# A change to a kernel

A Trainium2 kernel in raw Bass. Each change is traced through the code before it is run; then its result is given, and at the end why.

## The inputs

From the reference program:

~~~python
D_MODEL = 1024
BATCH = 1
SEQ = 256
DEPTH = 2
N_EVEN = (DEPTH + 1) // 2
N_ODD = DEPTH // 2
N_SUB = 3
RMS_EPS = 1e-6
FFN_RES = 0.5
D_FF = ((8 * D_MODEL // 3 + 127) // 128) * 128
POOL_WINDOWS = (2, 4, 8, 16)
POOL_GROUPS = len(POOL_WINDOWS)
POOL_DIM = D_MODEL // 2
POOL_GROUP_DIM = POOL_DIM // POOL_GROUPS
D_SSM = D_MODEL
SSD_HEADDIM = 64
SSD_HEADS = D_SSM // SSD_HEADDIM
SSD_GROUPS = 2
D_STATE = 128
CONV_K = 4
CONV_DIM = D_SSM + 2 * SSD_GROUPS * D_STATE
SSD_CHUNK = 128
IN_AB = POOL_DIM + D_SSM + CONV_DIM + SSD_HEADS
OUT_AB = POOL_DIM + D_SSM
MLA_HEADS = 16
QK_NOPE = 64
QK_ROPE = 32
V_DIM = 64
Q_LORA = 768
KV_LORA = 256
IN_MLA = Q_LORA + KV_LORA + QK_ROPE
ROPE_THETA = 10000.0
Q_BLOCK = 128
DEPTH_2 = 1
MEM_LEN = 256
HEAD_DIM = 64
N_HEADS = D_MODEL // HEAD_DIM
N_KV_GROUPS = 4
HEADS_PER_GROUP = N_HEADS // N_KV_GROUPS
CMP_BLOCK = 32
CMP_STRIDE = 16
SEL_BLOCK = 64
SEL_TOP_N = 16
WINDOW = 512
SEL_Q_CHUNK = 16
CONV_CH = D_MODEL
CONV_WIDTH = 31
def setup_inputs(seed=0):
    out = dict(first_inputs(seed))
    for name, value in second_inputs(seed + 1).items():
        if name != "x":
            out[name + "_2"] = value
    return out
def setup_inputs(seed=0):
    import zlib
    import numpy as np
    out = dict(_drawn_inputs(seed))
    spreads = {}
    factors = {'pool_scale': 6.117,
     'ssd_conv_b': 7.591,
     'ssd_d': 8.0,
     'ssd_norm_g': 4.305,
     'mla_q_norm_g': 8.0,
     'mla_kv_norm_g': 8.0,
     'norm_mix_g_2': 6.385,
     'conv_dw_b_2': 11.392,
     'conv_ln_g_2': 23.351,
     'conv_ln_b_2': 21.917,
     'cmp_pos_2': 3.568,
     'norm_x_g_2': 168.146,
     'norm_ffn_g_2': 11.502,
     'final_norm_g_2': 22.836}
    for name, (base, spread) in spreads.items():
        noise = np.random.default_rng([zlib.crc32(name.encode()), seed]).standard_normal(out[name].shape)
        drawn = base * np.exp(spread * noise) if base else spread * noise
        out[name] = __import__('jax').numpy.asarray(drawn.astype(out[name].dtype))
    for name, factor in factors.items():
        out[name] = (out[name] * factor).astype(out[name].dtype)
    return out
~~~

## The kernel

This version passes the check below. Parts that the changes do not touch are left out, as marked.

~~~python
from contextlib import ExitStack
import math
import numpy as np
import concourse.bass as bass
from concourse import mybir
F32 = mybir.dt.float32
F32R = mybir.dt.float32r
I32 = mybir.dt.int32
ALU = mybir.AluOpType
ACT = mybir.ActivationFunctionType
AX = mybir.AxisListType.X
P = 128
D = 1024
L = 256
QT = L // P
KT = D // P
FF = 2816
FT = FF // P
FG = FT // 2
EPS = 1e-6
NEG = -1e30
BLK = 1024
RING = 6
MODC = 512
N_MOD = 2 * 9 * D // MODC
HEADS = 16
# ... lines 27 to 41 left out
SML, NSML = offsets(SMALL)
# ... lines 43 to 45 left out
def build(nc, a):
    n_stream = N_BLOCKS
    ctx = ExitStack()
    with ctx:
        def sb(name, shape, dt=F32):
            return ctx.enter_context(nc.sbuf_tensor(name, shape, dt))
        def sem(name):
            return ctx.enter_context(nc.semaphore(name))
# ... lines 54 to 56 left out
            def up(self, by=1):
                self.n += by
                return by
# ... lines 60 to 68 left out
        g_lo = sb("g_lo", [P, 2, L], F32R)
        cols = sb("cols", [P, NCOL])
        small = sb("small", [P, NSML])
        cst = sb("cst", [P, NCST])
        modc = sb("modc", [P, 144])
        sg = sb("sg", [P, 8])
        grow = sb("grow", [P, D])
        cb = sb("cb", [P, KT, 32])
        biasc = sb("biasc", [P, QT, 16, HEADS])
# ... lines 78 to 84 stand in the diff
        def col(name, i=0, n=1):
            return cols[:, COL[name][0] + i:COL[name][0] + i + n]
        def cs(name, lo=0, hi=None, rows=P):
            s, e = CST[name]
            return cst[0:rows, s + lo:(e if hi is None else s + hi)]
        def sm(name, lo=0, hi=None, rows=slice(0, P)):
            s, e = SML[name]
            return small[rows, s + lo:(e if hi is None else s + hi)]
        def ar(at, *shape, parts=slice(0, P)):
            n = int(np.prod(shape))
            assert at + n <= AW, (at, shape)
            v = arena[parts, at:at + n]
# ... lines 97 to 99 left out
                return v.rearrange("p (a b c) -> p a b c", b=shape[1], c=shape[2])
            return v
        ident = cs("ident")
# ... lines 103 to 109 stand in the diff
        diag_made, row_summed, row_kept = sem("gate_diagonal_made"), sem("gate_row_summed"), sem("gate_row_kept")
# ... lines 111 to 116 stand in the diff
        def split_hi(act, h):
            s = h % RING
            act.wait_ge(landed[s], 16 * (h // RING + 1))
            if h >= RING:
                act.wait_ge(used, h - (RING - 1))
            E.activation(w_hi[:, s, :], raw[:, s, :], ACT.Copy).then_inc(hi_done, 1)
        def split_lo(dve, h):
            s = h % RING
# ... lines 125 to 128 left out
        def next_split():
# ... lines 130 to 134 left out
            def _(act):
                split_hi(act, h)
            @block.vector
            def _(dve):
                split_lo(dve, h)
            for work in meanwhile:
                work()
        owed = [0]
        def pay_splits():
            while owed[0]:
                owed[0] -= 1
                next_split()
# ... lines 147 to 152 stand in the diff
                    sp.wait_ge(lo_done, i * RING + (s - RING + 1))
                    sp.dma_start(raw[:, s, :], a["stream"][bass.ds(i * RING + s, 1), :, :]
                                 .rearrange("a p n -> p (a n)")).then_inc(landed[s], 16)
            for h in range(n_stream // RING * RING, n_stream):
                sp.wait_ge(lo_done, h - RING + 1)
                sp.dma_start(raw[:, h % RING, :], a["stream"][h, :, :]).then_inc(landed[h % RING], 16)
        oh = ar(0, 512, parts=slice(0, 33))
        ohd = ar(512, 512, parts=slice(0, 32))
        relx = ar(1024, 16, parts=slice(0, 33))
        @block.gpsimd
        def _(pool):
# ... lines 164 to 191 stand in the diff
            dve.wait_ge(mod_used, c * 2 + 2)
            if not first:
                dve.wait_ge(mod_cols, c)
            VE.tensor_copy(modp, ps[6][:, :]).then_inc(mod_kept, 1)
        def mod_turn(pe, c, first=False):
            pe.wait_ge(mod_kept, c + 1)
            if not first:
                pe.wait_ge(mod_added, c)
            for j in range(4):
                last = TE.matmul(ps[7][:, j:j + 1], modp[:, j * P:(j + 1) * P], cs("sel"), start=True, stop=True)
            last.then_inc(mod_cols, 1)
        def mod_add(dve, c):
            dve.wait_ge(mod_cols, c + 1)
            sl = slice(c * 4, c * 4 + 4) if isinstance(c, int) else bass.ds(c * 4, 4)
            bl = slice(COL["mod_b"][0] + c * 4, COL["mod_b"][0] + c * 4 + 4) if isinstance(c, int) \
                else bass.ds(c * 4 + COL["mod_b"][0], 4)
# ... lines 208 to 215 stand in the diff
        def _(dve):
            dve.wait_ge(A.sem, A.n)
            VE.tensor_copy(cb[:, :, :], st[:, 0:8].unsqueeze(2).to_broadcast([P, KT, 32])).then_inc(V.sem, V.up())
        def bias_tables():
            @block.tensor
            def _(pe):
                pe.wait_ge(V.sem, V.n)
                pe.wait_ge(G.sem, G.n)
                pe.wait_ge(inputs.sem, inputs.n)
                TE.matmul(ps[0][0:16, :], relx, oh, start=True, stop=True).then_inc(T.sem, T.up())
                for q in range(QT):
# ... lines 227 to 263 stand in the diff
                    dve.wait_ge(first_in.sem, first_in.n)
                mod_keep(dve, c, first=c == 0)
            @block.tensor
            def _(pe):
                mod_turn(pe, c, first=c == 0)
# ... lines 269 to 307 stand in the diff
                @block.scalar
                def _(act):
                    act.wait_ge(V.sem, V.n)
                    act.wait_ge(A.sem, A.n)
                    for q in range(QT):
                        for s, (b, e) in enumerate(segs):
                            E.activation(dst(q)[:, b:e], src(q)[:, b:e], ACT.Square,
                                           accum_out=st[:, q * n + s:q * n + s + 1]).then_inc(A.sem, A.up())
                @block.vector
                def _(dve):
                    dve.wait_ge(A.sem, A.n)
                    for q in range(QT):
                        for s, (b, e) in enumerate(segs):
                            i = q * n + s
                            VE.tensor_scalar(st[:, 8 + i:9 + i], st[:, i:i + 1], 1.0 / (e - b), EPS,
                                               ALU.mult, ALU.add).then_inc(V.sem, V.up())
                @block.gpsimd
                def _(pool):
                    pool.wait_ge(V.sem, V.n)
                    GE.tensor_tensor(st[:, 16:16 + 2 * n], st[:, 8:8 + 2 * n],
                                       st[:, 60:61].to_broadcast([P, 2 * n]), ALU.pow).then_inc(G.sem, G.up())
                @block.vector
                def _(dve):
                    dve.wait_ge(G.sem, G.n)
                    for q in range(QT):
                        for s, (b, e) in enumerate(segs):
                            i = q * n + s
                            VE.tensor_scalar(dst(q)[:, b:e], src(q)[:, b:e], st[:, 16 + i:17 + i], None, ALU.mult).then_inc(V.sem, V.up())
                        for f in range(2):
                            src_ready[q, f] = V.n
                src = dst
            def pair_slot(kt):
                return (tmp if kt < 4 else act_s)[:, (kt // 2) % 2, :]
            entry = (V.n, A.n)
# ... lines 342 to 345 left out
            def transpose_tile(kt):
                @block.tensor
                def _(pe):
                    if kt == 0:
                        pe.wait_ge(A.sem, entry[1])
                    prior = kt - 2
                    if kt >= 4 and prior % 2 == 0:
                        pe.wait_ge(V.sem, emptied[prior])
                    if kt >= 4 and prior % 2 == 1:
                        pe.wait_ge(A.sem, emptied[prior])
                    for q in range(QT):
                        pe.wait_ge(V.sem, src_ready[q, kt // 4])
                        last = TE.transpose(bank_of(kt)[:, q * P:(q + 1) * P], src(q)[:, kt * P:(kt + 1) * P], ident)
                    last.then_inc(T.sem, T.up())
                turned_at[kt] = T.n
            def empty_tile(kt):
                bank, slot = bank_of(kt)[:, 0:L], pair_slot(kt)[:, (kt % 2) * L:(kt % 2 + 1) * L]
                if kt % 2 == 0:
                    @block.vector
                    def _(dve):
                        dve.wait_ge(T.sem, turned_at[kt])
                        dve.wait_ge(A.sem, entry[1])
                        if scale is None:
                            VE.tensor_copy(slot, bank).then_inc(V.sem, V.up())
                        elif shift is None:
                            VE.tensor_scalar(slot, bank, scale(kt), None, ALU.mult).then_inc(V.sem, V.up())
                        else:
                            VE.tensor_scalar(slot, bank, scale(kt), shift(kt), ALU.mult, ALU.add).then_inc(V.sem, V.up())
                    emptied[kt] = V.n
                else:
                    @block.scalar
                    def _(act):
                        act.wait_ge(T.sem, turned_at[kt])
                        act.wait_ge(V.sem, entry[0])
                        if scale is None:
                            E.activation(slot, bank, ACT.Copy).then_inc(A.sem, A.up())
                        elif shift is None:
                            E.activation(slot, bank, ACT.Copy, scale=scale(kt)).then_inc(A.sem, A.up())
                        else:
                            E.activation(slot, bank, ACT.Identity, scale=scale(kt), bias=shift(kt)).then_inc(A.sem, A.up())
# ... lines 386 to 390 left out
                def _(act):
                    act.wait_ge(V.sem, emptied[kt])
                    act.wait_ge(A.sem, emptied[kt + 1])
                    E.activation(hi2, src2, ACT.Copy).then_inc(A.sem, A.up())
# ... lines 395 to 400 left out
                def _(dve):
                    dve.wait_ge(A.sem, hi_step[kt])
                    VE.tensor_tensor(lo2, src2, hi2.bitcast(F32), ALU.subtract).then_inc(V.sem, V.up())
# ... lines 404 to 417 left out
            def _(act):
                act.wait_ge(V.sem, V.n)
                act.wait_ge(T.sem, T.n)
                act.wait_ge(used, blocks["pe"])
                E.activation(t_hi[:, kt:kt + n, :].rearrange("p a b -> p (a b)"), src, ACT.Copy).then_inc(A.sem, A.up())
            @block.vector
            def _(dve):
                dve.wait_ge(A.sem, A.n)
                VE.tensor_tensor(t_lo[:, kt:kt + n, :].rearrange("p a b -> p (a b)"), src,
                                   t_hi[:, kt:kt + n, :].rearrange("p a b -> p (a b)").bitcast(F32), ALU.subtract).then_inc(V.sem, V.up())
# ... lines 428 to 459 left out
        def rows_product(n_kt, width, kt0=0, kind=None, put_off=False, chained=False):
# ... lines 461 to 507 left out
                    def _(pe):
                        gate_products(pe)
                    @block.scalar
                    def _(act):
                        gate_keep(act, kind)
# ... lines 513 to 536 left out
            def _(act):
                act.wait_ge(T.sem, T.n)
                act.wait_ge(used, blocks["pe"])
                act.wait_ge(V.sem, V.n)
                E.activation(tmp[0:n, 0, 0:L], bank[0:n, 0:L], ACT.Copy).then_inc(A.sem, A.up())
# ... lines 542 to 556 left out
            def _(pe):
                pe.wait_ge(A.sem, A.n)
                for q in range(QT):
                    last = TE.transpose(bank[:, q * n:(q + 1) * n], tmp[0:n, 0, q * P:(q + 1) * P], ident[0:n, 0:n])
                last.then_inc(T.sem, T.up())
# ... lines 562 to 593 left out
        def mod_first(c):
# ... lines 595 to 601 left out
        def ffn(call, n_mod, mod0, residual):
# ... lines 603 to 609 left out
            def pe_body(pe, i, first, last_body, mod):
# ... lines 611 to 631 left out
                if last_body:
                    for q in range(QT):
                        qs = slice(q * P, (q + 1) * P)
                        for t in range(2):
# ... lines 636 to 639 left out
                            for f in range(2):
                                fs = slice(f * 512, (f + 1) * 512)
# ... lines 642 to 651 left out
                for t in range(2):
# ... lines 653 to 655 left out
                    for q in range(QT):
                        qs = slice(q * P, (q + 1) * P)
                        for f in range(2):
                            fs = slice(f * 512, (f + 1) * 512)
# ... lines 660 to 687 left out
            def act_body(act, i, static, mod, more):
# ... lines 689 to 722 left out
            def emit(lo, hi, mod_of):
                loop = hi - lo > 1
                @block.tensor
                def _(pe):
# ... lines 727 to 729 left out
                    if loop:
                        with pe.Fori(lo, hi) as i:
                            pe_body(pe, i, False, False, mod_of(i))
                    else:
                        pe_body(pe, lo, lo == 0, lo == FG - 1, mod_of(lo))
                @block.scalar
                def _(act):
                    if loop:
                        with act.Fori(lo, hi) as i:
                            act_body(act, i, False, mod_of(i), True)
                    else:
                        m = mod_of(lo)
                        act_body(act, lo, True, m, m is not None and lo + 1 < n_mod)
                @block.vector
                def _(dve):
                    if loop:
                        with dve.Fori(lo, hi) as i:
                            dve_body(dve, i, False, mod_of(i))
                    else:
                        dve_body(dve, lo, True, mod_of(lo))
# ... lines 750 to 779 left out
        def add_residual(kind):
            for q in range(QT):
                @block.vector
                def _(dve):
# ... lines 784 to 795 left out
                    for f in range(2):
                        fs = slice(f * 512, (f + 1) * 512)
                        if kind is not None:
                            dve.wait_ge(V.sem, V.n - 1)
                            VE.tensor_tensor(x[:, q, fs], x[:, q, fs], product[:, f, :], ALU.add).then_inc(V.sem, V.up())
# ... lines 801 to 808 stand in the diff
                def _(dve):
                    dve.wait_ge(T.sem, T.n)
                    dve.wait_ge(used, blocks["pe"])
                    dve.wait_ge(A.sem, A.n)
                    dve.wait_ge(mod_added, (max(sh, sc) + 8) // 4)
# ... lines 814 to 826 stand in the diff
        xc = ar(3108, 12, L)
        up = ar(6180, 4, 272)
        zt = ar(7268, QT, D)
        xdt, xde = ar(0, QT, D), ar(2048, D)
# ... lines 831 to 835 left out
        flat = {id(v): ar(s0 + 32 * k, 32) for k, v in enumerate((dtr, dtm, dte, dtu, dtv, adt, acs, eacs))}
# ... lines 837 to 841 left out
        def _(pool):
            pool.wait_ge(T.sem, T.n)
            pool.wait_ge(used, blocks["pe"])
            GE.memset(xb[:, :, 0:3], 0.0).then_inc(G.sem, G.up())
            GE.memset(up[:, :, 0:16], 0.0).then_inc(G.sem, G.up())
        def step_sizes():
            narrow_turn(16, ps[7])
            @block.vector
            def _(dve):
                dve.wait_ge(T.sem, T.n)
                dve.wait_ge(used, blocks["pe"])
                for q in range(QT):
                    VE.tensor_tensor(dtr[:, q, :], ps[7][:, q * 16:(q + 1) * 16], rowv[:, 0:16], ALU.add).then_inc(V.sem, V.up())
# ... lines 855 to 860 left out
            def _(act):
                act.wait_ge(V.sem, V.n)
                E.activation(dte, dtu, ACT.Exp).then_inc(A.sem, A.up())
                E.activation(alog, rowv[:, 16:32], ACT.Exp).then_inc(A.sem, A.up())
            @block.vector
            def _(dve):
                dve.wait_ge(A.sem, A.n)
                VE.tensor_scalar(dtu, dte, 1.0, None, ALU.add).then_inc(V.sem, V.up())
            @block.scalar
            def _(act):
                act.wait_ge(V.sem, V.n)
                E.activation(dtv, dtu, ACT.Ln).then_inc(A.sem, A.up())
# ... lines 873 to 887 left out
        def evac_xbc(pair, bank):
            dst = xb[:, 2 * pair:2 * pair + 2, 3:259] if pair < 6 else up[:, 2 * pair - 12:2 * pair - 10, 16:272]
            @block.scalar
            def _(act):
                act.wait_ge(T.sem, T.n)
                act.wait_ge(used, blocks["pe"])
                act.wait_ge(V.sem, V.n)
                E.activation(dst, bank[:, :].rearrange("p (a b) -> p a b", b=L), ACT.Copy).then_inc(A.sem, A.up())
# ... lines 896 to 898 left out
            def _(dve):
                dve.wait_ge(A.sem, A.n)
                dve.wait_ge(G.sem, G.n)
                for k in range(4):
                    for tl in (2 * pair, 2 * pair + 1):
# ... lines 904 to 906 left out
                        else:
                            VE.scalar_tensor_tensor(out=xc[:, tl, :], in0=xb[:, tl, k:k + L],
                                                      scalar=col("conv_w", 12 * k + tl), in1=xc[:, tl, :],
                                                      op0=ALU.mult, op1=ALU.add).then_inc(V.sem, V.up())
# ... lines 911 to 913 left out
            def _(act):
                act.wait_ge(V.sem, V.n)
                E.activation(xc[:, 2 * pair:2 * pair + 2, :], xc[:, 2 * pair:2 * pair + 2, :], ACT.Silu).then_inc(A.sem, A.up())
# ... lines 917 to 923 left out
        def window_step():
# ... lines 925 to 927 left out
            def _(dve):
                if step == 0:
                    dve.wait_ge(A.sem, A.n)
                    dve.wait_ge(G.sem, G.n)
                if step < 7:
                    dve.wait_ge(V.sem, V.n)
                for g, win in enumerate(windows):
# ... lines 935 to 937 left out
                    if step < 4 and w_ < win:
                        cur = up[:, g, :] if step == 0 else win_buf[g][1 - step % 2]
                        VE.tensor_tensor(win_buf[g][step % 2][:, 2 * w_:272], cur[:, 2 * w_:272],
                                           cur[:, w_:272 - w_], ALU.add).then_inc(V.sem, V.up())
                    elif step == 4:
                        VE.tensor_scalar(out[:, 16:272], total[:, 16:272], 1.0 / win, None, ALU.mult).then_inc(V.sem, V.up())
                    elif step == 5:
# ... lines 945 to 950 stand in the diff
        while win_at[0] < 7:
            window_step()
# ... lines 953 to 957 left out
        def _(pe):
            pe.wait_ge(V.sem, V.n)
            for c in range(QT):
# ... lines 961 to 966 stand in the diff
        @block.vector
        def _(dve):
# ... lines 969 to 974 left out
            for g in range(4):
                VE.tensor_scalar(tmp[:, g // 2, (g % 2) * L:(g % 2 + 1) * L],
                                   ps[4 + g // 2][:, (g % 2) * L:(g % 2 + 1) * L], col("pool_scale", g), None, ALU.mult).then_inc(V.sem, V.up())
# ... lines 978 to 996 left out
                def _(act):
                    act.wait_ge(V.sem, V.n)
                    E.activation(dend, dend, ACT.Exp).then_inc(A.sem, A.up())
                    E.activation(eacs, acs, ACT.Exp).then_inc(A.sem, A.up())
            if n % 2 == 0 and n < 4:
                @block.vector
                def _(dve):
                    dve.wait_ge(T.sem, T.n)
                    dve.wait_ge(used, blocks["pe"])
                    VE.tensor_copy(xs[:, q, t0 * P:(t0 + 4) * P], bank[:, :]).then_inc(V.sem, V.up())
# ... lines 1007 to 1070 left out
            def _(act):
                act.wait_ge(V.sem, less_at[n])
                E.activation(decay[:, n % 2, :], decay[:, n % 2, :], ACT.Exp).then_inc(A.sem, A.up())
# ... lines 1074 to 1076 left out
        for n in range(-1, 8):
# ... lines 1078 to 1083 left out
                def _(pe):
                    for g_ in range(2):
                        last = TE.matmul(ps[4 + g_][:, :], xc[:, 10 + g_, P:2 * P], state[:, g_ * 512:(g_ + 1) * 512],
                                         start=True, stop=True)
                    last.then_inc(T.sem, T.up())
# ... lines 1089 to 1108 left out
            def _(dve):
# ... lines 1110 to 1121 left out
                if n in (4, 5):
                    dve.wait_ge(V.sem, gone_at[n])
                    VE.tensor_tensor(ys[:, 1, gs], ys[:, 1, gs], act_s[:, n % 2, :], ALU.add).then_inc(V.sem, V.up())
                    dve.wait_ge(T.sem, y_at[3])
                    VE.tensor_tensor(ys[:, 0, gs], ys[:, 0, gs], ps[n % 2][:, :], ALU.add).then_inc(V.sem, V.up())
# ... lines 1127 to 1131 left out
        def _(dve):
            dve.wait_ge(V.sem, V.n)
            for g in range(2):
                dve.wait_ge(T.sem, y_at[5 + 2 * g])
                VE.tensor_tensor(ys[:, 1, g * 512:(g + 1) * 512], ys[:, 1, g * 512:(g + 1) * 512], ps[2 + g][:, :],
                                   ALU.add).then_inc(V.sem, V.up())
            for g in range(2):
                dve.wait_ge(V.sem, V.n - 1)
                VE.tensor_tensor(ys[:, 1, g * 512:(g + 1) * 512], ys[:, 1, g * 512:(g + 1) * 512],
                                   zt[:, 1, g * 512:(g + 1) * 512], ALU.mult).then_inc(V.sem, V.up())
        turn(lambda q: ys[:, q, :], KT, [(0, 512), (512, 1024)], lambda k: col("ssd_norm", k), None,
             dst=lambda q: xs[:, q, :])
        rows_product(12, D, kind=(mod_at(0, 5), 1.0), put_off=True)
        add_residual((mod_at(0, 5), 1.0))
        mod_first(PRE + FG)
        norm_x(lambda k, n: col("norm_g", 16 + k, n), (mod_at(0, 6), mod_at(0, 7)))
        ffn(1, FG, PRE + FG, (mod_at(0, 8), 0.5))
        mod_first(PRE + 2 * FG)
        norm_x(lambda k, n: col("norm_g", 24 + k, n), (mod_at(1, 0), mod_at(1, 1)))
        ffn(2, N_MOD - PRE - 2 * FG, PRE + 2 * FG, (mod_at(1, 2), 0.5))
        def attention(n, spans, dk, scores, values, dv, out, scale, bias, prepare=None, v0=0):
            at = [0]
            for kts in spans:
                at.append(at[-1] + P * len(kts))
            width = at[-1]
            prep_done, prep_free, exp_done, sc_free, pt_done, pt_evac, out_done = {}, {}, {}, {}, {}, {}, {}
            s_used, pv_done = {}, {}
            start = (V.n, A.n)
            for step in range(n + 3):
                h = step
                if prepare is not None and h < n:
                    prepare(h, prep_done, prep_free, start)
                h = step - 1
                if 0 <= h < n:
# ... lines 1166 to 1180 left out
                    def _(dve):
                        dve.wait_ge(T.sem, prep_free[h])
                        if bias is None:
                            VE.tensor_scalar(sl, bank[:, 0:width], scale, None, ALU.mult).then_inc(V.sem, V.up())
# ... lines 1185 to 1214 left out
                    def _(act):
                        act.wait_ge(T.sem, s_used[h])
                        E.activation(tmp[:, h % 2, 0:width], pbank[:, 0:width], ACT.Copy).then_inc(A.sem, A.up())
                        pt_evac[h] = A.n
# ... lines 1219 to 1234 left out
                    def _(dve):
                        dve.wait_ge(T.sem, pv_done[h])
                        dve.wait_ge(A.sem, exp_done[h])
                        out(dve, h, obank, sums, rinv)
                        out_done[h] = V.n
# ... lines 1240 to 1253 left out
        def _(dve):
# ... lines 1255 to 1257 left out
            TWO_PI = 2 * math.pi
            parts, rest = [], TWO_PI
# ... lines 1260 to 1284 left out
        def _(act):
            act.wait_ge(V.sem, V.n)
            E.activation(sinr, ang, ACT.Sin).then_inc(A.sem, A.up())
            E.activation(cosr, rnd, ACT.Sin).then_inc(A.sem, A.up())
# ... lines 1289 to 1301 left out
        rows_product(KT, D, put_off=True)
# ... lines 1303 to 1322 left out
        rows_product(6, D, put_off=True)
# ... lines 1324 to 1332 left out
        def _(dve):
            dve.wait_ge(A.sem, A.n)
            for q in range(QT):
                q3 = qm[:, q, :].rearrange("p (h d) -> p h d", d=96)
                rope(dve, None, q3[:, :, 64:96], q, HEADS, q3[:, :, 64:80], q3[:, :, 80:96])
        for part in range(2):
            rows_product(2, D, kt0=6, chained=True, put_off=True)
            def keep_kv(q):
                for f in range(2):
                    src = ps[2 * q + f][:, :].rearrange("p (h d) -> p h d", d=P)
# ... lines 1343 to 1378 left out
        rows_product(KT, D, kind=(mod_at(1, 5), 1.0), put_off=True)
# ... lines 1380 to 1382 left out
        def norm_rows(gain):
            @block.gpsimd
            def _(pool):
                pool.wait_ge(V.sem, V.n)
                pool.dma_start(grow[:, :], a[gain][0:1, :].to_broadcast([P, D])).then_inc(later.sem, later.up(16))
            for q in range(QT):
                @block.scalar
                def _(act):
# ... lines 1391 to 1393 left out
                    for f in range(2):
                        fs = slice(f * 512, (f + 1) * 512)
                        act.wait_ge(V.sem, x_ready[q, f])
                        E.activation(ar(XN, QT, D)[:, q, fs], x[:, q, fs], ACT.Square, scale=1.0 / 32,
                                       accum_out=st[:, 2 * q + f:2 * q + f + 1]).then_inc(A.sem, A.up())
# ... lines 1399 to 1406 left out
                def _(dve):
                    dve.wait_ge(G.sem, G.n)
                    dve.wait_ge(later.sem, later.n)
                    for f in range(2):
                        fs = slice(f * 512, (f + 1) * 512)
# ... lines 1412 to 1450 left out
            def _(act):
                act.wait_ge(T.sem, T.n)
                act.wait_ge(used, blocks["pe"])
                act.wait_ge(V.sem, cin_step.get(pair - 2, cin_at))
                E.activation(s, bank[:, L:2 * L], ACT.Sigmoid).then_inc(A.sem, A.up())
            @block.vector
            def _(dve):
                dve.wait_ge(A.sem, A.n)
                VE.tensor_tensor(cin[:, pair, 30:286], bank[:, 0:L], s, ALU.mult).then_inc(V.sem, V.up())
# ... lines 1460 to 1463 left out
                def _(act):
                    act.wait_ge(T.sem, T.n)
                    act.wait_ge(used, blocks["pe"])
                    E.activation(gates[:, :, :].rearrange("p a b -> p (a b)"), ps[7][:, 0:96], ACT.Sigmoid).then_inc(A.sem, A.up())
# ... lines 1468 to 1486 left out
        def _(pool):
            pool.wait_ge(V.sem, V.n)
            pool.wait_ge(A.sem, A.n)
            GE.memset(act_s[:, :, :], 0.0).then_inc(G.sem, G.up())
        def evac_cmp_in(pair, bank):
            b3 = bank[:, :].rearrange("p (a b) -> p a b", b=L)
            dst = cmp_in[pair]
            @block.scalar
            def _(act):
                act.wait_ge(T.sem, T.n)
                act.wait_ge(used, blocks["pe"])
                for half in range(2):
                    src = b3[64 * half:64 * half + 64]
# ... lines 1500 to 1526 left out
        for kind in range(2):
            src = cmp_in[kind]
# ... lines 1529 to 1589 left out
        for _i in range(5):
# ... lines 1591 to 1596 left out
        rows_product(KT, D, chained=True, put_off=True)
# ... lines 1598 to 1621 left out
        def _(act):
            act.wait_ge(V.sem, V.n)
            E.activation(square, cv, ACT.Square).then_inc(A.sem, A.up())
# ... lines 1625 to 1650 left out
        def _(act):
            act.wait_ge(V.sem, V.n)
            E.activation(pn, pn, ACT.Exp).then_inc(A.sem, A.up())
# ... lines 1654 to 1669 left out
            def _(dve):
                dve.wait_ge(T.sem, T.n)
                dve.wait_ge(used, blocks["pe"])
                VE.tensor_scalar(rstd, ps[7][:, 0:L], 1.0 / D, EPS, ALU.mult, ALU.add).then_inc(V.sem, V.up())
            @block.scalar
            def _(act):
                act.wait_ge(V.sem, V.n)
                E.activation(rstd, rstd, ACT.Sqrt).then_inc(A.sem, A.up())
            @block.vector
            def _(dve):
                dve.wait_ge(A.sem, A.n)
                VE.reciprocal(rstd, rstd).then_inc(V.sem, V.up())
                dve.wait_ge(V.sem, V.n)
                VE.tensor_tensor(cv, cv, rstd.unsqueeze(1).to_broadcast([P, KT, L]), ALU.mult).then_inc(V.sem, V.up())
            @block.scalar
            def _(act):
                act.wait_ge(V.sem, V.n)
                for k in range(KT):
                    E.activation(cv[:, k, :], cv[:, k, :], ACT.Silu, scale=col("ln_g", k), bias=col("ln_b", k)).then_inc(A.sem, A.up())
# ... lines 1689 to 1697 left out
            def _(act):
                act.wait_ge(T.sem, T.n)
                act.wait_ge(used, blocks["pe"])
                act.wait_ge(V.sem, V.n)
                E.activation(tmp[:, 1, :], ps[6][:, :], ACT.Copy).then_inc(A.sem, A.up())
# ... lines 1703 to 1725 left out
        rows_product(KT, D, chained=True)
# ... lines 1727 to 1742 left out
        def _(dve):
# ... lines 1744 to 1746 left out
            for q in range(QT):
                for f in range(2):
                    fs = slice(f * 512, (f + 1) * 512)
# ... lines 1750 to 1766 left out
        def _(dve):
            dve.wait_ge(biasld.sem, biasld.n)
# ... lines 1769 to 1788 left out
        rows_product(KT, D, put_off=True)
        kx, vx, qx, ox = ar(2048, KT, L), ar(4096, QT, D), ar(6144, KT, L), ar(8192, QT, D)
        @block.tensor
        def _(pe):
            pe.wait_ge(later.sem, later.n)
# ... lines 1794 to 1797 left out
        rows_product(KT, D, put_off=True)
# ... lines 1799 to 1811 left out
        rows_product(KT, D, put_off=True)
# ... lines 1813 to 1817 left out
        def _(sp):
            sp.wait_ge(V.sem, V.n)
            sp.dma_start(a["out"].rearrange("(q p) d -> p q d", p=P), x[:, :, :]).then_inc(stored.sem, stored.up(16))
            sp.wait_ge(stored.sem, stored.n)
# ... lines 1822 to 1841 left out
def pack_stream(i):
    ab, mi, w = i["ab_w_in"][0], i["mla_w_in"][0], i["w_in_2"][0]
    uq, ukv, xkv = i["mla_w_uq"][0], i["mla_w_ukv"][0], i["xkv_w_2"][0]
    parts = [
# ... lines 1846 to 1879 left out
def pack_small(i):
# ... lines 1881 to 1884 left out
    relb = np.concatenate([i["rel_bias_2"], np.zeros((96, 16), f)], axis=0)
# ... lines 1886 to 1937 left out
~~~

## The check

Each version is built for the chip and then run in the instruction-level simulator with its race detector on. The run must end, and the outputs must be finite and agree with the reference within bounds. A version can fail by a data race, a semaphore race, a deadlock, NaN or inf, wrong values, a read of memory that it has not written, or a refusal by the build. The simulator fills memory that was never written with NaN and refuses most reads of bytes that still belong to an earlier tile.

## Change 1, to the kernel above

~~~diff
--- before.py
+++ after.py
@@ -78,7 +78,8 @@
         st = sb("st", [P, 64])
         rowv = sb("rowv", [P, 48])
         posi = sb("posi", [P, QT], I32)
-        AW = 16448
+        u_keep = sb("u_keep", [16, 384])
+        AW = 16464
         arena = sb("arena", [P, AW])
         ps = [ctx.enter_context(nc.psum_tensor(f"ps{i}", [P, 512], F32)) for i in range(8)]
         u_dram = nc.dram_tensor("u_scratch", [HEADS, P, 384], F32, kind="Internal").ap()
@@ -103,7 +104,7 @@
         V, A, T, G = Count("vector_steps"), Count("scalar_steps"), Count("tensor_steps"), Count("pool_steps")
         landed = [sem(f"block_landed{i}") for i in range(RING)]
         hi_done, lo_done, used = sem("block_hi_done"), sem("block_lo_done"), sem("block_used")
-        mod_landed = [sem("mod_landed0"), sem("mod_landed1")]
+        mod_landed = [[sem(f"mod_landed{pair}{half}") for half in range(2)] for pair in range(3)]
         mod_used = sem("mod_half_used")
         gated, gate_hi, gate_lo = sem("hidden_gated"), sem("hidden_hi_done"), sem("hidden_lo_done")
         silu_done = sem("silu_done")
@@ -111,6 +112,7 @@
         mod_kept, mod_cols, mod_added = sem("mod_kept"), sem("mod_columns"), sem("mod_added")
         inputs, later, scratch, stored = Count("inputs_landed"), Count("rows_landed"), Count("scratch_stored"), Count("output_stored")
         biasld, first_in = Count("bias_landed"), Count("columns_and_constants_landed")
+        small_in = Count("small_weights_landed")
         block = ctx.enter_context(nc.Block())
         E, VE, TE, GE = nc.scalar, nc.vector, nc.tensor, nc.gpsimd
         blocks = {"pe": 0, "hi": 0, "lo": 0}
@@ -147,6 +149,8 @@
         @block.sync
         def _(sp):
             for s in range(RING):
+                if s == 2:
+                    sp.wait_ge(mod_landed[0][1], 32)
                 sp.dma_start(raw[:, s, :], a["stream"][s, :, :]).then_inc(landed[s], 16)
             with sp.Fori(1, n_stream // RING) as i:
                 for s in range(RING):
@@ -164,28 +168,41 @@
             for dst, src in ((cols[:, :], a["cols"]), (cst[:, :], a["const"])):
                 pool.dma_start(dst, src).then_inc(first_in.sem, first_in.up(16))
             for dst, src in ((x[:, :, :], a["x"].rearrange("(q p) d -> p q d", p=P)),
-                             (small[:, :], a["small"]), (rowv[:, :], a["rows"][0:1, :].to_broadcast([P, 48])),
+                             (rowv[:, :], a["rows"][0:1, :].to_broadcast([P, 48])),
                              (posi[:, :], a["positions"]), (oh, a["onehot"][:, 0:512]), (ohd, a["onehot"][0:32, 512:1024]),
                              (relx[0:32, :], a["small"][0:32, SML["relb"][0]:SML["relb"][1]])):
                 pool.dma_start(dst, src).then_inc(inputs.sem, inputs.up(16))
+            pool.dma_start(small[:, :], a["small"]).then_inc(small_in.sem, small_in.up(16))
             GE.memset(relx[32:33, :], NEG).then_inc(G.sem, G.up())
             pool.wait_ge(G.sem, G.n)
             GE.memset(st[:, 60:62], -0.5).then_inc(G.sem, G.up())
-        mraw = ar(2048, 2, 4, MODC)
-        modp = ar(6144, MODC)
-        def mod_load(act, half, c, first=False):
-            if not first:
+        PRE = 4
+        modp = ar(1616, MODC)
+        mraw = [[ar(2128 + (2 * pair + half) * 4 * MODC, 4, MODC) for half in range(2)] for pair in range(3)]
+        def mod_pair(c):
+            return c % 3 if isinstance(c, int) and c < PRE else 1
+        def mod_load(act, half, c, extra=0):
+            if isinstance(c, int) and c < 3:
+                pass
+            elif isinstance(c, int) and c <= PRE:
+                act.wait_ge(mod_used, max((c - 3) * 2 + half + 1, extra))
+            else:
                 act.wait_ge(mod_used, c * 2 + (half - 1))
-            act.dma_start(mraw[:, half, :, :], (a["mod_w"][c, half, :, :] if isinstance(c, int) else
+            pair = mod_pair(c)
+            act.dma_start(mraw[pair][half], (a["mod_w"][c, half, :, :] if isinstance(c, int) else
                           a["mod_w"][bass.ds(c, 1), half, :, :].rearrange("a p n -> p (a n)"))
-                          .rearrange("p (t n) -> p t n", t=4)).then_inc(mod_landed[half], 16)
+                          .rearrange("p (t n) -> p t n", t=4)).then_inc(mod_landed[pair][half], 16)
+        def mod_landings(c):
+            if isinstance(c, int) and c < PRE:
+                return 16 * (c // 3 + 1)
+            return c * 16 - 16 * (PRE - 2)
         def mod_products(pe, c, first=False):
             for half in range(2):
-                pe.wait_ge(mod_landed[half], c * 16 + 16)
+                pe.wait_ge(mod_landed[mod_pair(c)][half], mod_landings(c))
                 if half == 0 and not first:
                     pe.wait_ge(mod_kept, c)
                 for t in range(4):
-                    last = TE.matmul(ps[6][32 * t:32 * t + 32, :], cb[:, half * 4 + t, :], mraw[:, half, t, :],
+                    last = TE.matmul(ps[6][32 * t:32 * t + 32, :], cb[:, half * 4 + t, :], mraw[mod_pair(c)][half][:, t, :],
                                      start=(half == 0), stop=(half == 1), tile_position=(0, 32 * t))
                 last.then_inc(mod_used, 1)
         def mod_keep(dve, c, first=False):
@@ -208,8 +225,9 @@
             VE.tensor_tensor(modc[:, sl], ps[7][:, 0:4], cols[:, bl], ALU.add).then_inc(mod_added, 1)
         @block.scalar
         def _(act):
-            for half in range(2):
-                mod_load(act, half, 0, first=True)
+            for c in range(3):
+                for half in range(2):
+                    mod_load(act, half, c)
             act.wait_ge(first_in.sem, first_in.n)
             E.activation(st[:, 0:8], col("c", 0, 8), ACT.Silu).then_inc(A.sem, A.up())
         @block.vector
@@ -227,37 +245,55 @@
                     for n in range(N_CMP):
                         d0 = 256 + q * P - (16 * n + 31)
                         last = TE.matmul(ps[1][:, (q * 16 + n) * 16:(q * 16 + n + 1) * 16], ohd[:, d0:d0 + P],
-                                         sm("relb", rows=slice(0, 32)), start=True, stop=True)
+                                         relx[0:32, :], start=True, stop=True)
                 last.then_inc(T.sem, T.up())
             @block.vector
             def _(dve):
                 dve.wait_ge(T.sem, T.n)
                 dve.wait_ge(used, blocks["pe"])
-                VE.tensor_copy(ar(1100, 512, parts=slice(0, 16)), ps[0][0:16, :]).then_inc(V.sem, V.up())
+                VE.tensor_copy(u_keep[:, :], ps[0][0:16, 0:384]).then_inc(V.sem, V.up())
                 for q in range(QT):
                     VE.tensor_copy(biasc[:, q, 0:N_CMP, :],
                                      ps[1][:, q * 256:q * 256 + N_CMP * 16].rearrange("p (n h) -> p n h", h=16)).then_inc(V.sem, V.up())
-            @block.scalar
-            def _(act):
-                act.wait_ge(V.sem, V.n)
-                act.dma_start(u_dram, ar(1100, 384, parts=slice(0, 16)).unsqueeze(1)
-                                      .to_broadcast([HEADS, P, 384])).then_inc(scratch.sem, scratch.up(16))
-        PRE = 5
+        def normalize(src, dst, src_ready, landed_first=None):
+            pooled = {}
+            halves = (slice(0, 512), slice(512, 1024))
+            for q in range(QT):
+                @block.scalar
+                def _(act):
+                    act.wait_ge(A.sem, A.n)
+                    act.wait_ge(T.sem, T.n)
+                    act.wait_ge(used, blocks["pe"])
+                    if landed_first is not None:
+                        act.wait_ge(landed_first.sem, landed_first.n)
+                    for f, fs in enumerate(halves):
+                        act.wait_ge(V.sem, src_ready[q, f])
+                        E.activation(dst(q)[:, fs], src(q)[:, fs], ACT.Square, scale=1.0 / 32,
+                                       accum_out=st[:, 2 * q + f:2 * q + f + 1]).then_inc(A.sem, A.up())
+                @block.gpsimd
+                def _(pool):
+                    pool.wait_ge(A.sem, A.n)
+                    GE.tensor_scalar(st[:, 8 + q:9 + q], st[:, 2 * q:2 * q + 1], st[:, 2 * q + 1:2 * q + 2], EPS,
+                                       ALU.add, ALU.add).then_inc(G.sem, G.up())
+                    pool.wait_ge(G.sem, G.n)
+                    GE.tensor_tensor(st[:, 16 + q:17 + q], st[:, 8 + q:9 + q], st[:, 60:61], ALU.pow).then_inc(G.sem, G.up())
+                pooled[q] = G.n
+            @block.vector
+            def _(dve):
+                for q in range(QT):
+                    dve.wait_ge(G.sem, pooled[q])
+                    for f, fs in enumerate(halves):
+                        VE.tensor_scalar(dst(q)[:, fs], src(q)[:, fs], st[:, 16 + q:17 + q], None, ALU.mult).then_inc(V.sem, V.up())
+                        src_ready[q, f] = V.n
+        XN = AW - 2048
+        first_norm = {(q, f): V.n for q in range(QT) for f in range(2)}
         for c in range(PRE):
-            if c == 2:
-                for _i in range(RING):
-                    next_split()
-                bias_tables()
             @block.tensor
             def _(pe):
                 if c == 0:
                     pe.wait_ge(V.sem, V.n)
                     pe.wait_ge(first_in.sem, first_in.n)
                 mod_products(pe, c, first=c == 0)
-            @block.scalar
-            def _(act):
-                for half in range(2):
-                    mod_load(act, half, c + 1)
             @block.vector
             def _(dve):
                 if c == 0:
@@ -269,39 +305,28 @@
             @block.vector
             def _(dve):
                 mod_add(dve, c)
+            if c == 0:
+                @block.scalar
+                def _(act):
+                    for half in range(2):
+                        mod_load(act, half, 3)
+                bias_tables()
+            if c == 1:
+                normalize(lambda q: x[:, q, :], lambda q: ar(XN, QT, D)[:, q, :], first_norm, landed_first=inputs)
+                for _i in range(2):
+                    next_split()
+        @block.scalar
+        def _(act):
+            for half in range(2):
+                mod_load(act, half, PRE, extra=2 * PRE)
         x_ready = {}
         kt_ready = {}
         turned = {"at": (0, 0)}
-        def turn(src, n_kt, segs=None, scale=None, shift=None, kt0=0, dst=None, ready=None):
-            halves = (slice(0, 512), slice(512, 1024))
+        def turn(src, n_kt, segs=None, scale=None, shift=None, kt0=0, dst=None, ready=None, done=False):
             src_ready = ready or {(q, f): V.n for q in range(QT) for f in range(2)}
-            pooled = {}
             if segs and segs[0] == (0, D):
-                for q in range(QT):
-                    @block.scalar
-                    def _(act):
-                        act.wait_ge(A.sem, A.n)
-                        act.wait_ge(T.sem, T.n)
-                        act.wait_ge(used, blocks["pe"])
-                        for f, fs in enumerate(halves):
-                            act.wait_ge(V.sem, src_ready[q, f])
-                            E.activation(dst(q)[:, fs], src(q)[:, fs], ACT.Square, scale=1.0 / 32,
-                                           accum_out=st[:, 2 * q + f:2 * q + f + 1]).then_inc(A.sem, A.up())
-                    @block.gpsimd
-                    def _(pool):
-                        pool.wait_ge(A.sem, A.n)
-                        GE.tensor_scalar(st[:, 8 + q:9 + q], st[:, 2 * q:2 * q + 1], st[:, 2 * q + 1:2 * q + 2], EPS,
-                                           ALU.add, ALU.add).then_inc(G.sem, G.up())
-                        pool.wait_ge(G.sem, G.n)
-                        GE.tensor_tensor(st[:, 16 + q:17 + q], st[:, 8 + q:9 + q], st[:, 60:61], ALU.pow).then_inc(G.sem, G.up())
-                    pooled[q] = G.n
-                @block.vector
-                def _(dve):
-                    for q in range(QT):
-                        dve.wait_ge(G.sem, pooled[q])
-                        for f, fs in enumerate(halves):
-                            VE.tensor_scalar(dst(q)[:, fs], src(q)[:, fs], st[:, 16 + q:17 + q], None, ALU.mult).then_inc(V.sem, V.up())
-                            src_ready[q, f] = V.n
+                if not done:
+                    normalize(src, dst, src_ready)
                 src = dst
             elif segs:
                 n = len(segs)
@@ -801,8 +826,7 @@
                         else:
                             VE.tensor_tensor(x[:, q, fs], x[:, q, fs], ps[2 * q + f][:, :], ALU.add).then_inc(V.sem, V.up())
                         x_ready[q, f] = V.n
-        XN = AW - 2048
-        def norm_x(gain, mods=None):
+        def norm_x(gain, mods=None, ready=None):
             if mods is not None:
                 sh, sc = mods
                 @block.vector
@@ -814,13 +838,14 @@
                     VE.scalar_tensor_tensor(out=sg[:, :], in0=modc[:, sc:sc + 8], scalar=1.0, in1=gain(0, 8),
                                               op0=ALU.add, op1=ALU.mult).then_inc(V.sem, V.up())
                 turn(lambda q: x[:, q, :], KT, [(0, D)], lambda k: sg[:, k:k + 1], lambda k: modc[:, sh + k:sh + k + 1],
-                     dst=lambda q: ar(XN, QT, D)[:, q, :], ready=dict(x_ready) or None)
+                     dst=lambda q: ar(XN, QT, D)[:, q, :], ready=ready or dict(x_ready), done=ready is not None)
             else:
                 turn(lambda q: x[:, q, :], KT, [(0, D)], lambda k: gain(k, 1), None,
-                     dst=lambda q: ar(XN, QT, D)[:, q, :], ready=dict(x_ready) or None)
+                     dst=lambda q: ar(XN, QT, D)[:, q, :], ready=dict(x_ready))
         def mod_at(layer, which):
             return layer * 72 + which * 8
-        norm_x(lambda k, n: col("norm_g", k, n), (mod_at(0, 0), mod_at(0, 1)))
+        owed[0] = RING - 2
+        norm_x(lambda k, n: col("norm_g", k, n), (mod_at(0, 0), mod_at(0, 1)), ready=first_norm)
         ffn(0, FG, PRE, (mod_at(0, 2), 0.5))
         norm_x(lambda k, n: col("norm_g", 8 + k, n), (mod_at(0, 3), mod_at(0, 4)))
         xb = ar(0, 12, 259)
@@ -945,6 +970,10 @@
                         VE.tensor_tensor(out[:, 16:32], total[:, 16:32], cs("recip", 16 * g, 16 * g + 16), ALU.mult).then_inc(V.sem, V.up())
                     elif step == 6:
                         VE.tensor_tensor(out[:, 16:272], out[:, 16:272], up[:, g, 16:272], ALU.subtract).then_inc(V.sem, V.up())
+        @block.scalar
+        def _(act):
+            act.dma_start(u_dram, u_keep[:, :].unsqueeze(1)
+                          .to_broadcast([HEADS, P, 384])).then_inc(scratch.sem, scratch.up(16))
         meanwhile.append(window_step)
         rows_product(KT, D, chained=True, put_off=True)
         meanwhile.clear()
@@ -961,6 +990,8 @@
                 TE.matmul(ps[7][:, c * 16:(c + 1) * 16], cs("upper"), adt[:, c, :], start=True, stop=True)
             TE.matmul(ps[7][:, 32:48], cs("ones"), adt[:, 0, :], start=True, stop=True).then_inc(T.sem, T.up())
             for g in range(4):
+                if g == 0:
+                    pe.wait_ge(small_in.sem, small_in.n)
                 TE.matmul(ps[4 + g // 2][:, (g % 2) * L:(g % 2 + 1) * L], sm("pool_w", g * P, (g + 1) * P),
                             win_buf[g][WIN_LAST[g]][:, 16:272], start=True, stop=True).then_inc(T.sem, T.up())
         pooled_at = T.n
~~~

### Trace

1. Hunks in order.
- `u_keep` [16,384] is added and `AW` grows to 16464.
- `mod_landed` becomes 3 pairs × 2 halves, and `small_in` is new.
- The sync queue waits on `mod_landed[0][1]` ≥ 32 before block 2.
- `small` leaves `inputs`.
- `PRE` goes from 5 to 4, `modp` and `mraw` move, `mod_load` and `mod_products` are rewritten, and `mod_landings` is new.
- The first three modulation chunks load at once.
- `bias_tables` reads `relx` and copies to `u_keep`; its store to `u_dram` moves to the mixer.
- `normalize` leaves `turn`, and the first call runs inside the preamble at c == 1.
- Two splits stay early and four become `owed`.
- `norm_x` takes `ready`.
- The pool matmuls wait for `small_in`.

2. Arena. `oh` 0–512, `ohd` 512–1024, `relx` 1024–1040, `modp` 1616–2128. Pair 0 is 2128–6224, pair 1 6224–10320, pair 2 10320–14416. `XN = AW - 2048` = 14416, ending at 16464. Nothing overlaps, so the early normalisation cannot hit a weight load still in flight. SBUF grows by 1536 + 64 bytes; the total cannot be formed, since `NCOL`, `NCST` and `NSML` are not printed.

3. Modulation slots. c = 0..3 use pairs 0,1,2,0, and c ≥ 4 (or a loop expression) uses pair 1. The load of c = 3 waits `mod_used` ≥ half+1, meaning c = 0's half has been read. The load of c = 4 waits max(2+half+1, 8) = 8. The load of c = 5 takes `c * 2 + (half - 1)` = 9 and 10, which is c = 4's products. Landings: c = 0,1,2 want 16, c = 3 wants 32 on pair 0, c = 4 wants 64−32 = 32 on pair 1, c = 5 wants 48, c = 14 wants 192. Pair 1 receives c = 1 and then 4,5,6…, so the totals agree. Two loads never share a semaphore in flight, because each waits for the matmuls that waited for the earlier one.

4. Can the sync wait stall for ever? It needs c = 3, half 1. Scalar issues that after `mod_used` ≥ 2, which needs c = 0's loads, `cb` and `first_in`. None of these needs a stream block. The two early splits use blocks 0 and 1, issued before the wait. No cycle. No later increment touches pair 0, so 32 has one meaning.

5. `owed[0] = RING - 2`: splits 2..5 are paid later by `pay_splits`; its calls are in left-out lines. For h < RING there is no `used` wait. The scalar load of c = 4 waits on products c = 0..3; vector reaches the keeps of c = 2 and c = 3 after `normalize` and two `split_lo`, all fed by earlier scalar work. No stall.

6. `bias_tables`: `relx[0:32, :]` is filled by a DMA counted in `inputs` (now 6 × 16 = 96), and the tensor engine waits `inputs.n`. Both matmul operands start at partition 0. `u_keep` is fully written, 384 columns. The later `u_dram` store has no wait of its own; scalar has by then passed `act.wait_ge(V.sem, V.n)` in `step_sizes`, far above the copy's count. Readers of `u_dram` are left out.

7. `small` readers: the printed one is `pool_w`, behind `pe.wait_ge(small_in.sem, small_in.n)`. Other `sm` readers are left out; tensor readers placed later follow that wait.

8. First normalisation. Squares overwrite `st[:, 0:4]`, which held Silu(c). `first_norm` holds the count after the `cb` copy, so `act.wait_ge(V.sem, src_ready[q, f])` orders this. `landed_first` orders `x`. The pool `pow` reads `st[:, 60:61]`: G already counts the memset before the second pool wait. Vector follows pool through `pooled[q]`.

9. What waits did moving `normalize` remove? Formerly the vector scaling steps came after every preamble `mod_keep` and `mod_add`, so the PE's `pe.wait_ge(V.sem, src_ready[q, kt // 4])` also proved that those PSUM reads had ended. Now `src_ready` is fixed at c == 1, before vector handles c = 2 and c = 3.

10. Which PSUM reads of c = 3 can still be open when `transpose_tile` starts? `ps[6]`: `mod_turn` makes the PE wait `mod_kept` ≥ 4, so that bank is free. `ps[7]`: `mod_add` for c = 3 reads `ps[7][:, 0:4]` after `mod_cols` = 4 and increments `mod_added` to 4. Only vector waits for that, before computing `sg`. The PE's next waits are `A.sem, entry[1]`, which covers scalar work not dependent on c = 3's add, and the early `src_ready`. For kt = 0..3 there is no `emptied` wait; `entry[0]`, which includes `sg`, is waited on by scalar in `empty_tile`, not by the PE.

11. Does a transpose among kt = 0..3 write `ps[7]`? `bank_of` is left out. The printed waits show kt = 4 depends on kt = 2 and kt = 5 on kt = 3, so four distinct banks serve kt 0..3 and two cycle afterwards. Row products fill `ps[0..3]`, so `ps[4..7]` is the likely set, but that is an inference. If it holds, the PE writes `ps[7]` while vector may still read it. The Trainium skill's PSUM page says a tensor write and a vector read of one bank and quadrant at once is a collision that hardware does not arbitrate. `ps[0]` and `ps[1]` are safe: the bias copies precede `src_ready` on vector.

12. Remaining places. `ffn(2)` now has n_mod = 36−4−22 = 10 instead of 9; the split of the loops is left out, with 11 already served by the other calls. The moved pair 1 (6224–10320) overlaps `up` and `zt` in the mixer; the memset into `up` waits `T.n`, after the last products. `mod_first`'s waits are left out.

13. Weighing. Slots, counts, deadlock and arena close. The open place is the lost order between `mod_add` of c = 3 on `ps[7]` and the first transposes: no printed wait on the PE covers it, and only the unseen bank choice could make it harmless. The forecast is a race on that bank, with a pass nearly as likely because `bank_of` is hidden.

Verdict before the run: it fails with a data race (chance of passing: 46 in 100).

### Result

The version failed with a data race.

~~~text
PsumBankConflict: PSUM bank conflict (core 0): DVE READ(ps7) and the earlier PE WRITE(ps7) both use PSUM bank 7, partitions 0-31, and nothing orders them: the earlier instruction is PE instruction #87 and engine DVE is only synchronized with PE instructions through #79.
Prior Instruction I-429 :  PE Matmult wait:S[vector_steps]>=7 out=[dt.float32@ps7_set+128:[[512, 128], [1, 128]]] in=[dt.float32@cst_set:[[913, 128], [1, 128]], dt.float32@arena_set+15824:[[16464, 128], [1, 128]]] start_tensor_calc=True stop_tensor_calc=True is_transpose=True tile_size=(128, 128) tile_position=(0, 0)  update:S[tensor_steps]++1
Current Instruction I-376 : DVE TensorTensor wait:S[mod_columns]>=4 out=[dt.float32@modc_set+12:[[144, 128], [1, 4]]] in=[dt.float32@ps7_set:[[512, 128], [1, 4]], dt.float32@cols_set+20:[[576, 128], [1, 4]]] op=AluOpType.add  update:S[mod_added]++1
~~~

## Trying a fix

Step 11 found it: PE #87 is the kt=3, q=1 transpose into `ps7`, unordered with `mod_add` for c=3 (`mod_columns`≥4). PE needs `mod_added`≥`PRE`. `PRE = 4` also completes 15 chunks before the second FFN's norm, which waits for (56+8)//4 = 16: likely deadlock.

~~~diff
--- before.py
+++ after.py
@@ -177,5 +177,5 @@
             pool.wait_ge(G.sem, G.n)
             GE.memset(st[:, 60:62], -0.5).then_inc(G.sem, G.up())
-        PRE = 4
+        PRE = 5
         modp = ar(1616, MODC)
         mraw = [[ar(2128 + (2 * pair + half) * 4 * MODC, 4, MODC) for half in range(2)] for pair in range(3)]
@@ -196,5 +196,5 @@
             if isinstance(c, int) and c < PRE:
                 return 16 * (c // 3 + 1)
-            return c * 16 - 16 * (PRE - 2)
+            return c * 16 - 16 * (PRE - 3)
         def mod_products(pe, c, first=False):
             for half in range(2):
@@ -311,4 +311,6 @@
                     for half in range(2):
                         mod_load(act, half, 3)
+                    for half in range(2):
+                        mod_load(act, half, 4)
                 bias_tables()
             if c == 1:
@@ -320,4 +322,7 @@
             for half in range(2):
                 mod_load(act, half, PRE, extra=2 * PRE)
+        @block.tensor
+        def _(pe):
+            pe.wait_ge(mod_added, PRE)
         x_ready = {}
         kt_ready = {}
~~~

The new wait puts every preamble read of `ps7` before the transposes. With `PRE` 5, chunk 4 reloads pair 1 after `mod_used` 3 and 4; its landing target is 32 and chunk 5's is 48. The first FFN then ends at 16 chunks, as needed; likely `mod_first` only loads. The three early pairs and early normalisation stay. Left-out readers of `small` and the four delayed splits remain the risk. Chance of passing: 73 in 100.

The patched version failed with a data race.

~~~text
RaceCondition: Single-core race (core 0)
READ(sg) without proper synchronization with prior op WRITE(sg) which is DVE instruction #21, but this READ is only synchronized with DVE instructions through #20.
Prior Instruction I-426 : DVE TensorScalarPtr wait:S[mod_added]>=4 out=[dt.float32@sg_set:[[8, 128], [1, 8]]] in=[dt.float32@modc_set+8:[[144, 128], [1, 8]], 1, dt.float32@cols_set+152:[[576, 128], [1, 8]]] op0=AluOpType.add reverse0=False op1=AluOpType.mult reverse1=False apply_transpose=False is_tensor_scalar_addr=False is_scalar_tensor_tensor=True is_tensor_tensor_scan=False negate_second_output=False  update:S[vector_steps]++1
[cut]
~~~

### A second try, on top of the first

The bank conflict is gone; a second race it hid now shows, from the same early `src_ready`. DVE #21 writes `sg`. Counting DVE instructions to there makes #20 `mod_add` of c=4, the one the added PE wait covers. The read's own line is cut. Printed readers are `empty_tile`'s two branches: scalar waits `entry[0]`, which counts `sg`; vector waits only `turned_at` and `entry[1]`. So the reader is likely vector's kt=0 step. Formerly `src_ready` counted scaling steps placed after `sg`, so the PE's wait on it, passed on through `turned_at`, also proved `sg` written. `normalize` at c=1 puts those counts before `sg`. Program order on vector is not enough here; the vector branch gets its own wait for `entry[0]`, which serves kt=0, 2, 4 and 6.

~~~diff
--- before.py
+++ after.py
@@ -395,4 +395,5 @@
                     def _(dve):
                         dve.wait_ge(T.sem, turned_at[kt])
+                        dve.wait_ge(V.sem, entry[0])
                         dve.wait_ge(A.sem, entry[1])
                         if scale is None:
~~~

`entry[0]` counts `sg`, and every vector increment in it precedes the wait in vector's own order, so the read is ordered and nothing can stall. Later calls of `turn` only repeat an order they already had. No space or landing total changes. What remains is a third order lost to the early normalisation, a left-out reader of `small`, or the left-out paying of the four delayed splits. Chance of passing: 77 in 100.

The patched version passed the check.

The pass confirms the wait on `mod_added` and vector's wait for `entry[0]` in the simulator; the patched version was not run on a chip. The reader's line of the second message is cut; that this one wait on vector cleared the race bears out that vector was the reader. Both faults are cured with more order than needed: kt 0 to 2 also wait for the last `mod_add`, though the bank is met at kt 3, and the `entry[0]` wait stands in every `turn`. There it does not only repeat an order, as the second try had it: in a later `norm_x` the PE's wait for kt 0 stops at `src_ready[1, 0]`, one count below `entry[0]`, so vector's kt 0 step now also waits for the last scaling step. `PRE = 5` gives up one part; the "likely deadlock" given for `PRE = 4` guessed at left-out lines, and no run tested it alone.

## Why change 1 failed

The bank rule comes from the message and the Trainium skill's PSUM page: a tensor write and a VectorE read of one bank and quadrant must be ordered. Before the change the scaling stood after all the preamble `mod_add` steps on vector, so the PE's `src_ready` wait protected the bank. The page says the chip raises an error and mostly returns wrong data when they meet; the q = 0 transpose would also overwrite the four columns. Chip timing was not run.

The second rule: program order on vector does not make a result readable by its next instruction; the Trainium skill's VectorE page reports a per-partition scalar operand read stale in that case, and gives a semaphore as one cure.

The trace in hindsight. Steps 9 to 11 decided it: the early `src_ready`, the unprotected `mod_add` of c = 3, then `ps[7]`.

Step 11's bank choice was an inference from the wait pattern, since `bank_of` is left out; the message confirms `ps7` for kt = 3. Step 12 leaned on unseen loop splits, and steps 6 and 7 on unseen readers. Step 12 also did not weigh the second FFN's `mod_added` wait against the smaller `PRE`, so step 13 counted the deadlock question as closed without support.

Step 9 stopped early. The moved scaling also stood between the `sg` write and its first vector read, which the trace did not notice and the first try missed.

The patched version keeps the three pairs and the sync wait but loads chunk 4 early; its rewritten landing formula still subtracts 32, so every landing target stays as it was. Its pass eases the doubts of steps 3 to 5 for that arrangement in the simulator, not for `PRE = 4`.

To carry over. When a stage is moved earlier, list what later engines learned from its semaphore count: here a wait for scaled rows had also proved that a PSUM bank was read out and that `sg` was written, and each of these needs another wait once the count comes earlier, unless a wait that stays still proves it, as `mod_kept` does for `ps[6]`.
